# A change to a kernel

A Trainium2 kernel in Tile for eight cores. Each change is traced through the code before it is run; then its result is given, and at the end why.

## The inputs

From the reference program:

~~~python
D_MODEL = 1024
BATCH = 1
SEQ = 256
DEPTH = 1
DEC_BATCH = 1
DEC_SEQ = 512
PAST_LEN = 128
GRID_W = 64
N_MEM = 256
ATT_HEADS = 8
ATT_KV_HEADS = 2
HEAD_DIM = 64
ATT_WIDTH = ATT_HEADS * HEAD_DIM
KV_WIDTH = ATT_KV_HEADS * HEAD_DIM
Q_BLOCK = 128
ROPE_THETA = 10000.0
ROPE_AXIS_DIM = HEAD_DIM // 2
CONV_WIDTH = D_MODEL - ATT_WIDTH
CONV_KSIZE = 31
MIX_WIDTH = ATT_WIDTH + CONV_WIDTH
IN_WIDTH = ATT_WIDTH + 2 * KV_WIDTH + 2 * CONV_WIDTH
MEM_HEADS = 4
MEM_HEAD_DIM = D_MODEL // MEM_HEADS
N_GROUPS = 4
EXPERTS_PER_GROUP = 8
N_EXPERTS = N_GROUPS * EXPERTS_PER_GROUP
TOP_K = 2
D_EXPERT = 256
LN_EPS = 1e-5
RMS_EPS = 1e-6
DEEPNORM_ALPHA = (2.0 * DEPTH) ** 0.25
DEEPNORM_BETA = (8.0 * DEPTH) ** -0.25
kernel_name = 'hybrid_bidir_encoder_gqa_conformer_hmoe'
~~~

The reference program's inputs, by name, type and shape, before any split over the cores:

~~~text
x_prompt: bfloat16 [1, 256, 1024]
x_sample: bfloat16 [1, 512, 1024]
mem_prompt: bfloat16 [1, 256, 1024]
mem_sample: bfloat16 [1, 256, 1024]
ln_in_g: bfloat16 [1024]
ln_in_b: bfloat16 [1024]
ln_mem_g: bfloat16 [1024]
ln_mem_b: bfloat16 [1024]
w_in: bfloat16 [1, 1024, 1792]
q_norm_g: bfloat16 [1, 64]
k_norm_g: bfloat16 [1, 64]
conv_w: bfloat16 [1, 31, 512]
conv_b: bfloat16 [1, 512]
conv_ln_g: bfloat16 [1, 512]
conv_ln_b: bfloat16 [1, 512]
w_mix_out: bfloat16 [1, 1024, 1024]
ln1_g: bfloat16 [1, 1024]
ln1_b: bfloat16 [1, 1024]
w_cq: bfloat16 [1, 1024, 1024]
w_ck: bfloat16 [1, 1024, 1024]
w_cv: bfloat16 [1, 1024, 1024]
w_co: bfloat16 [1, 1024, 1024]
ln2_g: bfloat16 [1, 1024]
ln2_b: bfloat16 [1, 1024]
w_router_g: bfloat16 [1, 1024, 4]
b_router_g: bfloat16 [1, 4]
w_router_e: bfloat16 [1, 4, 1024, 8]
b_router_e: bfloat16 [1, 4, 8]
w_e_gate: bfloat16 [1, 32, 1024, 256]
w_e_up: bfloat16 [1, 32, 1024, 256]
w_e_down: bfloat16 [1, 32, 256, 1024]
ln3_g: bfloat16 [1, 1024]
ln3_b: bfloat16 [1, 1024]
~~~

## The kernel

This version passes the check below. Parts that the changes do not touch are left out, as marked.

~~~python
from concourse.libnrt import PhysicalAddress, get_dma_mask_from_physical, logical_to_physical_core_id
import ml_dtypes
import numpy as np
from concourse import mybir
import concourse.bass as bass
BF = mybir.dt.bfloat16
F = mybir.dt.float32
I32 = mybir.dt.int32
A = mybir.AluOpType
AF = mybir.ActivationFunctionType
X = mybir.AxisListType.X
G8 = [list(range(8))]
ALPHA = 2.0 ** 0.25
NS = 48
MW = 448
W = 158
MESH = ("core_a", "core_b", "hbm")
def input_shard_spec():
    return {
        "w_ck": (None, None, MESH),
        "w_cv": (None, None, MESH),
        "mem_prompt": (None, MESH, None),
        "mem_sample": (None, MESH, None),
    }
# ... lines 25 to 46 left out
def kernel(tc, ins, outs):
    nc = tc.nc
    V, S, Gp, T = nc.vector, nc.scalar, nc.gpsimd, nc.tensor
    pid = nc.partition_id()
# ... lines 51 to 53 left out
    xp, xs = ins["x_prompt"][0], ins["x_sample"][0]
    def act(out, in_, func=AF.Identity, **kw):
        return S.activation(out, in_, func, **kw)
    def a2a(dst, src, how, pat):
        with tc.collective(replica_groups=G8, shared_outs=[dst], sems=1) as cc:
            (recv,) = cc.sems
            cc.remote_dma_broadcast_einops(dst, src, remote_sem=recv, **{how: pat})
            cc.wait_inc(recv, 16, acquire=[dst])
    import contextlib
    with contextlib.ExitStack() as es:
        cp = es.enter_context(tc.sbuf_pool(name="cp", bufs=1))
# ... lines 65 to 69 left out
        def bank(dt=F, tag=None):
            tag = tag or ("s" if dt is F else "t")
            return pps[tag].tile([128, 512 if dt is F else 1024], dt, tag="b", name="bk")
        def fill(n, src):
            pw = bank(tag="s")
            for _ in range(n):
                T.matmul(pw[:, 0:src.shape[1]], lhsT=wu[:, 0:128], rhs=src, start=True, stop=True)
        tctr = [0]
        def st(shape, dt, name=None):
            tctr[0] += 1
            return cp.tile(shape, dt, name=f"{name or 't'}{tctr[0]}", tag=f"{name or 't'}{tctr[0]}")
        e2_cm = tc.sbuf_pool(name="e2", bufs=1, side="right")
        e2 = e2_cm.__enter__()
        ep_cm = tc.sbuf_pool(name="ep", bufs=1)
        ep = ep_cm.__enter__()
        xa = ep.tile([128, 1024], BF, name="xa")
        xb = ep.tile([96, 1024], BF, name="xb")
        cst = cp.tile([128, 480], BF, name="cst")
        tab = cp.tile([128, 132], F, name="tab")
        vr = cp.tile([72, 128], BF, name="vr")
        cwr = cp.tile([124, 128], BF, name="cwr")
        qg = cp.tile([128, 2, 64], BF, name="qg")
        mh = cp.tile([128, 16], F, name="mh")
        V.memset(xa[32:64, :], 0.0)
        V.memset(xb[0:32, :], 0.0)
        V.memset(mh[:], -0.5)
        row = {}
        r = 0
        vecs = ["ln_in_g", "ln_in_b", "ln_mem_g", "ln_mem_b", "ln1_g", "ln1_b", "ln2_g", "ln2_b",
                "conv_ln_g", "conv_ln_b"]
        for n in vecs:
            row[n] = r
            r += 4 if n.startswith("conv") else 8
        def load_vec(eng, n):
            v = ins[n]
            v = v[0] if len(v.shape) == 2 else v
            k = v.shape[0] // 128
            eng.dma_start(out=vr[row[n]:row[n] + k, :], in_=v.rearrange("(k p) -> k p", p=128))
        wq = ep.tile([128, 8, 768], BF, name="wq")
        wc = ep.tile([128, 8, 1024], BF, name="wc")
        wck = ep.tile([128, 8, 128], BF, name="wck")
        wcv = ep.tile([128, 8, 128], BF, name="wcv")
        wm = wp.tile([128, 8, 1024], BF, name="wm")
        wcq = wp.tile([128, 8, 1024], BF, name="wcq")
        w_in = ins["w_in"][0].rearrange("(k p) n -> p k n", p=128)
        w_mix = ins["w_mix_out"][0]
        Y = nc.sync
        S.dma_start(out=xb[32:64, :], in_=ins["mem_prompt"][0])
        Y.dma_start(out=xa[64:128, :], in_=xs[bass.ds(pid * 64, 64), :])
        S.dma_start(out=xb[64:96, :], in_=ins["mem_sample"][0])
        Y.dma_start(out=xa[0:32, :], in_=xp[bass.ds(pid * 32, 32), :])
        Gp.dma_start(out=xa[32:47, :], in_=xp[bass.ds((pid * 32 + 32) % 256, 15), :])
        Gp.dma_start(out=xa[49:64, :], in_=xs[bass.ds((pid * 64 + 497) % 512, 15), :])
        Gp.dma_start(out=xb[0:15, :], in_=xp[bass.ds((pid * 32 + 241) % 256, 15), :])
        Gp.dma_start(out=xb[15:30, :], in_=xs[bass.ds((pid * 64 + 64) % 512, 15), :])
        S.dma_start(out=cst[:], in_=cst_d[:, :])
        load_vec(S, vecs[0])
        load_vec(S, vecs[1])
        S.dma_start(out=cwr[:], in_=ins["conv_w"][0].rearrange("t (c p) -> (t c) p", p=128))
        Y.dma_start(out=tab[:], in_=tab_d[bass.ds(pid, 1)].rearrange("o p c -> (o p) c"))
        load_vec(S, vecs[2])
        load_vec(S, vecs[3])
        S.dma_start(out=qg[:, 0, :], in_=ins["q_norm_g"][:, :].to_broadcast([128, 64]))
        S.dma_start(out=qg[:, 1, :], in_=ins["k_norm_g"][:, :].to_broadcast([128, 64]))
        cvb = cp.tile([1, 512], BF, name="cvb")
        wr = cp.tile([128, 8, 36], BF, name="wr")
        br = cp.tile([1, 36], BF, name="br")
        g3 = cp.tile([128, 1024], BF, name="g3")
        b3 = cp.tile([128, 1024], BF, name="b3")
        for i in range(0, 8, 2):
            Y.dma_start(out=wq[:, i:i + 2, :], in_=w_in[:, i:i + 2, 0:768])
        Y.dma_start(out=wck[:], in_=ins["w_ck"][0].rearrange("(k p) n -> p k n", p=128))
        Y.dma_start(out=wcv[:], in_=ins["w_cv"][0].rearrange("(k p) n -> p k n", p=128))
        for i in range(0, 8, 2):
            Y.dma_start(out=wc[:, i:i + 2, :], in_=w_in[:, i:i + 2, 768:1792])
        for n in vecs[4:]:
            load_vec(Y, n)
        Y.dma_start(out=cvb[:], in_=ins["conv_b"][0:1, :])
        def gate(t, src):
            V.tensor_copy(t, src)
        def gate_p(t, src):
            Gp.tensor_copy(t, src)
        def loads_1():
            gate(wm[:, :, 0:1], kvT[:, 0:8].unsqueeze(2))
            for h in range(2):
                Y.dma_start(out=wm[64 * h:64 * h + 64, 0:4, :],
                            in_=w_mix[256 * h:256 * h + 256, :].rearrange("(i d) n -> d i n", d=64))
            for i in range(4, 8, 2):
                Y.dma_start(out=wm[:, i:i + 2, :], in_=w_mix.rearrange("(k p) n -> p k n", p=128)[:, i:i + 2, :])
        def loads_2():
            gate_p(wcq[:, :, 0:1], mkv[:, 512:520].unsqueeze(2))
            gate_p(wr[:, :, 0:1], mkv[:, 512:520].unsqueeze(2))
            gate_p(g3[:, 0:1], mkv[:, 512:513])
            gate_p(b3[:, 0:1], mkv[:, 512:513])
            gate_p(br[0:1, 0:36], mkv[0:1, 512:548])
            for i in range(0, 8, 2):
                Y.dma_start(out=wcq[:, i:i + 2, :], in_=ins["w_cq"][0].rearrange("(k p) n -> p k n", p=128)[:, i:i + 2, :])
            for i in range(0, 8, 2):
                Y.dma_start(out=wco[:, i:i + 2, :], in_=ins["w_co"][0].rearrange("(k p) n -> p k n", p=128)[:, i:i + 2, :])
            Y.dma_start(out=wr[:, :, 0:4], in_=ins["w_router_g"][0].rearrange("(k p) g -> p k g", p=128))
            for g in range(4):
                Y.dma_start(out=wr[:, :, 4 + 8 * g:12 + 8 * g], in_=ins["w_router_e"][0, g].rearrange("(k p) e -> p k e", p=128))
            Y.dma_start(out=br[:, 0:4], in_=ins["b_router_g"][0:1, :])
            Y.dma_start(out=br[:, 4:36], in_=ins["b_router_e"].rearrange("o g e -> o (g e)"))
            Y.dma_start(out=g3[:], in_=ins["ln3_g"][:, :].to_broadcast([128, 1024]))
            Y.dma_start(out=b3[:], in_=ins["ln3_b"][:, :].to_broadcast([128, 1024]))
        ident, tri, iota, ones = cst[:, 0:128], cst[:, 128:256], cst[:, 256:352], cst[:, 352:480]
        identf = cp.tile([128, 128], F, name="identf")
        V.tensor_copy(identf[:], ident)
        wu = cp.tile([128, 512], BF, name="wu")
        V.memset(wu[:], 0.0)
        wu2 = cp.tile([128, 512], BF, name="wu2")
        V.memset(wu2[:], 0.0)
        def warm_after(n, src):
            S.copy(wu2[0:src.shape[0], 0:1], src)
            fill(n, wu2[:])
        warm = cp.tile([1, 2], F, name="warm")
        act(warm[:], mh[0:1, 0:2], AF.Tanh)
        vT = cp.tile([128, 32], F, name="vT")
        vT2 = cp.tile([128, 40], F, name="vT2")
        cwT = cp.tile([128, 124], F, name="cwT")
        hcl = cp.tile([128, 8], F, name="hcl")
        fill(18, wu[:])
        pv = bank(BF)
        T.transpose(pv[:, 0:124], cwr[:], ident[0:124, 0:124])
        V.tensor_scalar(out=cwT[:], in0=pv[:, 0:124], scalar1=0.5, scalar2=None, op0=A.mult)
        pv = bank(BF)
# ... lines 197 to 199 left out
        dg = e2.tile([128, 124, 128], BF, name="dg")
        def diag_pool(i0, i1, after):
            Gp.tensor_copy(dg[:, i0:i0 + 1, 0:1], after.unsqueeze(2))
            Gp.affine_select(out=dg[:, i0:i1, :], in_=cwT[:, i0:i1].unsqueeze(2).broadcast_to([128, i1 - i0, 128]),
                             pattern=[[0, i1 - i0], [-1, 128]], compare_op=A.is_equal, fill=0.0, base=0, channel_multiplier=1)
        def diags(E, i0, i1, after):
            (S.copy if E is S else E.tensor_copy)(dg[:, i0:i1, 0:1], after.unsqueeze(2))
            for i in range(i0, i1):
                if E is S:
                    S.mul(dg[:, i, :], ident, cwT[:, i:i + 1])
                else:
                    E.tensor_scalar(out=dg[:, i, :], in0=ident, scalar1=cwT[:, i:i + 1], scalar2=None, op0=A.mult)
        def late_vecs():
            pv = bank(BF)
            T.transpose(pv[:, 0:72], vr[:], ident[0:72, 0:72])
            V.tensor_copy(vT2[:], pv[:, 32:72])
            V.tensor_scalar(out=hcl[:], in0=vT2[:, 32:40], scalar1=0.5 / ALPHA, scalar2=None, op0=A.mult)
        def vt(n, k):
            c = row[n] + k
            return vT[:, c:c + 1] if c < 32 else vT2[:, c - 32:c - 31]
        def ln(halves, n, dst, eps=1e-5, after=None, warm=0):
            p = n
            s6 = st([128, 12], F, "s6")
            if after is not None:
                V.tensor_copy(s6[0:p, 0:12:6], after)
            for i, hf in enumerate(halves):
                V.bn_stats(out=s6[0:p, 6 * i:6 * i + 6], in_=hf)
                if warm and i == 0:
                    warm_after(warm, s6[0:p, 0:1])
            mv = st([128, 2], F, "mv")
            V.bn_aggr(out=mv[0:p, :], in_=s6[0:p, :])
            ve = st([128, 1], F, "ve")
            V.tensor_scalar(out=ve[0:p, :], in0=mv[0:p, 1:2], scalar1=eps, scalar2=None, op0=A.add)
            rs = st([128, 1], F, "rs")
            Gp.tensor_tensor(out=rs[0:p, :], in0=ve[0:p, :], in1=mh[0:p, 0:1], op=A.pow)
            if dst is None:
                return mv, rs
            nm = st([128, 1], F, "nm")
            V.scalar_tensor_tensor(out=nm[0:p, :], in0=mv[0:p, 0:1], scalar=-1.0, in1=rs[0:p, :], op0=A.mult, op1=A.mult)
            act(dst[0:p, 512:1024], halves[1], scale=rs[0:p, :], bias=nm[0:p, :])
            V.tensor_scalar(out=dst[0:p, 0:512], in0=halves[0], scalar1=mv[0:p, 0:1], scalar2=rs[0:p, :],
                            op0=A.subtract, op1=A.mult)
            return mv, rs
        def tevac(i, out, in_, gname, bname, k):
            if i % 2:
                act(out, in_, scale=vt(gname, k), bias=vt(bname, k))
            else:
                V.tensor_scalar(out=out, in0=in_, scalar1=vt(gname, k), scalar2=vt(bname, k), op0=A.mult, op1=A.add)
        xha = ep.tile([128, 1024], F, name="xha")
        xhb = ep.tile([96, 1024], F, name="xhb")
        hT = ep.tile([128, 8, W], BF, name="hT")
        hTa = cp.tile([128, 8, 128], BF, name="hTa")
        mT = ep.tile([128, 8, 64], BF, name="mT")
# ... lines 253 to 258 left out
        tA = cp.tile([128, 2, 64], F, name="tA")
        tB = cp.tile([128, 2, 32, 2], F, name="tB")
# ... lines 261 to 275 left out
        def rope(z, nh, ti, out_ap, nm):
            sq = ep.tile([128, nh, 64], F, name="sq" + nm, tag="rt" + nm)
            act(sq[:], z, AF.Square)
            ss = ep.tile([128, nh], F, name="ss" + nm)
            V.reduce_sum(out=ss[:], in_=sq[:], axis=X)
            V.tensor_scalar(out=ss[:], in0=ss[:], scalar1=1.0 / 64, scalar2=1e-6, op0=A.mult, op1=A.add)
            rs = ep.tile([128, nh], F, name="rs" + nm)
            Gp.tensor_tensor(out=rs[:], in0=ss[:], in1=mh[:, 0:nh], op=A.pow)
            zn = ep.tile([128, nh, 64], F, name="zn" + nm)
            t2 = ep.tile([128, nh, 32, 2], F, name="t2" + nm, tag="rt" + nm)
            zv = zn[:].rearrange("p h (i o) -> p h i o", o=2)
            V.tensor_tensor(out=zn[:], in0=z, in1=rs[:].unsqueeze(2).broadcast_to([128, nh, 64]), op=A.mult)
            parts = [(V, 0, nh)] if nh == 2 else [(V, 0, 8)]
            for E, a, b in parts:
                n = b - a
                for o in range(2):
                    E.tensor_tensor(out=t2[:, a:b, :, o], in0=zv[:, a:b, :, 1 - o],
                                    in1=tB[:, ti, :, o].unsqueeze(1).broadcast_to([128, n, 32]), op=A.mult)
                E.tensor_tensor(out=zn[:, a:b], in0=zn[:, a:b], in1=tA[:, ti, :].unsqueeze(1).broadcast_to([128, n, 64]), op=A.mult)
                for h0 in (0, 4)[:1 if nh == 2 else 2]:
                    h1 = min(b, h0 // 4 * 4 + 4)
                    if h1 <= h0:
                        continue
                    dst = out_ap[:, h0:h1] if nh == 2 else out_ap[:, h0 // 4, h0 % 4:h0 % 4 + h1 - h0]
                    E.tensor_tensor(out=dst, in0=zn[:, h0:h1], in1=t2[:, h0:h1].rearrange("p h i o -> p h (i o)"), op=A.add)
            return sq, rs
        fill(3, wu[:])
        ln([xb[:, 0:512], xb[:, 512:1024]], 96, xhb, after=xha[0:96, 0:2])
        for k in range(8):
            T.transpose(pb[k // 4][:, (k % 4) * 96:(k % 4 + 1) * 96], xhb[:, k * 128:(k + 1) * 128], identf[0:96, 0:96])
        kr = ep.tile([128, 2, 64], BF, name="kr")
        vv = ep.tile([128, 128], BF, name="vv")
        with tc.high_priority(offset=400):
            rope(zk[:, 0:128].rearrange("p (h d) -> p h d", d=64), 2, 1, kr[:], "k")
        S.copy(vv[:], zk[:, 128:256])
        pk = bank(BF)
        T.transpose(pk[:, 128:256], vv[:], ident)
        fill(2, wu[:])
        T.transpose(pk[:, 0:128], kr[:].rearrange("p h d -> p (h d)"), ident)
        kvT = ep.tile([128, 256], BF, name="kvT")
        with tc.high_priority(offset=400):
            V.tensor_copy(kvT[:], pk[:, 0:256])
        kva = e2.tile([128, 8, 2, 128], BF, name="kva")
        mTa = ep.tile([128, 8, 512], BF, name="mTa")
        kvav = kva[:].rearrange("p r a t -> p r (a t)")
        fill(7, wu[:])
        for k in (0, 4, 1, 5, 2, 6, 3, 7):
            tevac(k // 4, mT[:, k, :], pb[k // 4][:, k % 4 * 96 + 32:k % 4 * 96 + 96], "ln_mem_g", "ln_mem_b", k)
        hl = ep.tile([128, 8, 30], F, name="hl")
        for b in range(2):
            k0 = row["ln_in_g"] + 4 * b
            V.tensor_tensor(out=hl[:, 4 * b:4 * b + 4], in0=pb[b][:, 0:384].rearrange("p (k c) -> p k c", c=96)[:, :, 0:30],
                            in1=vT[:, k0:k0 + 4].unsqueeze(2).broadcast_to([128, 4, 30]), op=A.mult)
        for o in range(2):
            V.tensor_tensor(out=hT[:, :, 143 * o:143 * o + 15], in0=hl[:, :, 15 * o:15 * o + 15],
                            in1=vT[:, row["ln_in_b"]:row["ln_in_b"] + 8].unsqueeze(2).broadcast_to([128, 8, 15]), op=A.add)
        loads_1()
        with tc.collective(replica_groups=G8, shared_outs=[kvav, mTa[:]], sems=2) as cc:
            r1, r2 = cc.sems
            cc.remote_dma_broadcast_einops(kvav, kvT[:], remote_sem=r1, repeat="R p f -> S p R f")
            cc.remote_dma_broadcast_einops(mTa[:], mT[:].rearrange("p k t -> p (k t)"), remote_sem=r2, repeat="R p f -> S p R f")
            qs = ep.tile([128, 4, 2, 64], BF, name="qs")
            sqq, rsq = rope(zq[:].rearrange("p (h d) -> p h d", d=64), 8, 0, qs[:].rearrange("p i g d -> p g i d"), "q")
            diags(S, 20, 34, sqq[:].rearrange("p h d -> p (h d)")[:, 0:14])
            diags(V, 34, 44, hl[:, 0, 0:10])
            for i in range(44, 124, 10):
                diag_pool(i, i + 10, rsq[:, 0:1])
            cc.wait_inc(r1, 16, acquire=[kvav])
            cc.wait_inc(r2, 16, acquire=[mTa[:]])
        late_vecs()
        uT = e2.tile([128, 4, W], BF, name="uT")
        for c in range(4):
# ... lines 348 to 352 left out
            th = ep.tile([128, W], F, name=f"th{c}")
            act(th[:], pz[:, W:2 * W], AF.Tanh, scale=0.5)
            V.scalar_tensor_tensor(out=uT[:, c, :], in0=th[:], scalar=1.0, in1=pz[:, 0:W], op0=A.add, op1=A.mult)
        for s0, c2 in ((0, 128), (47, 129), (64, 128), (143, 129)):
            V.tensor_scalar(out=uT[:, :, s0:s0 + 15], in0=uT[:, :, s0:s0 + 15], scalar1=tab[:, c2:c2 + 1],
                            scalar2=None, op0=A.mult)
        pq = bank(BF)
        for i in range(4):
            T.transpose(pq[:, i * 128:(i + 1) * 128], qs[:, i].rearrange("p g d -> p (g d)"), ident)
        qTs = e2.tile([128, 4, 64], BF, name="qTs")
        qTp = e2.tile([128, 4, 32], BF, name="qTp")
        pqv = pq[:, 0:512].rearrange("p (i t) -> p i t", t=128)
        S.copy(qTs[:], pqv[:, :, 64:128])
        V.tensor_copy(qTp[:], pqv[:, :, 0:32])
        vTs = e2.tile([128, 8, 64], BF, name="vTs")
        vTp = e2.tile([128, 8, 32], BF, name="vTp")
        V.tensor_copy(vTs[:], kva[:, :, 1, 64:128])
        V.tensor_copy(vTp[:], kva[:, :, 1, 0:32])
        pvs = bank(BF)
        for j in range(4):
            T.transpose(pvs[:, j * 128:(j + 1) * 128], vTs[:, 2 * j:2 * j + 2, :].rearrange("p r t -> p (r t)"), ident)
        for j in range(2):
            T.transpose(pvs[:, (4 + j) * 128:(5 + j) * 128], vTp[:, 4 * j:4 * j + 4, :].rearrange("p r t -> p (r t)"), ident)
        vs = e2.tile([128, 6, 128], BF, name="vs")
        V.tensor_copy(vs[:].rearrange("p j d -> p (j d)"), pvs[:, 0:768])
        catT = cp.tile([128, 8, 128], BF, name="catT")
        Gp.memset(catT[:, 0:4, 32:64], 0.0)
        pat = bank(tag="h")
        patv = pat[:].rearrange("p (i t) -> p i t", t=128)
        def softmax(ps, n, scale, nm):
            m = st([128, 1], F, "m")
            V.reduce_max(out=m[:], in_=ps, axis=X)
            V.tensor_scalar(out=m[:], in0=m[:], scalar1=-scale, scalar2=None, op0=A.mult)
            sm = st([128, 1], F, "sm")
            P = e2.tile([128, n], BF, name="P" + nm)
            act(P[:], ps, AF.Exp, scale=scale, bias=m[:], accum_out=sm[:])
            V.reciprocal(sm[:], sm[:])
            V.tensor_scalar(out=P[:], in0=P[:], scalar1=sm[:], scalar2=None, op0=A.mult)
            return P
        U = []
# ... lines 393 to 395 left out
        uS, uP, uPT = {}, {}, {}
        def att_S(u):
            g, pr = U[u]
            sl = slice(64 * g, 64 * g + 64)
            ps = bank()
            if pr < 2:
                n = 512
                T.matmul(ps[:], lhsT=qTs[sl, 2 * pr:2 * pr + 2, :].rearrange("p i t -> p (i t)"), rhs=kva[sl, :, 0, 64:128], start=True, stop=True)
            else:
                n = 256
                T.matmul(ps[:, 0:256], lhsT=qTp[sl].rearrange("p i t -> p (i t)"), rhs=kva[sl, :, 0, 0:32], start=True, stop=True)
            uP[u] = softmax(ps[:, 0:n], n, 0.125, f"{g}{pr}")
        def att_T(u):
            g, pr = U[u]
            nj = 4 if pr < 2 else 2
            pt = bank(BF)
            for j in range(nj):
                T.transpose(pt[:, j * 128:(j + 1) * 128], uP[u][:, j * 128:(j + 1) * 128], ident)
            PT = e2.tile([128, nj * 128], BF, name=f"PT{g}{pr}")
            if pr % 2:
                S.copy(PT[:], pt[:, 0:nj * 128])
            else:
                V.tensor_copy(PT[:], pt[:, 0:nj * 128])
            uPT[u] = PT
        def att_PV(u):
            g, pr = U[u]
            sl = slice(64 * g, 64 * g + 64)
            j0, nj = (0, 4) if pr < 2 else (4, 2)
            dst = patv[sl, 2 * pr:2 * pr + 2, 64:128] if pr < 2 else patv[sl, :, 0:32]
            for j in range(nj):
                T.matmul(dst, lhsT=vs[:, j0 + j, sl], rhs=uPT[u][:, j * 128:(j + 1) * 128], start=j == 0, stop=j == nj - 1)
        for u in range(3):
            att_S(u)
        mkv = e2.tile([128, 1024], BF, name="mkv")
        mv8 = mTa[:].rearrange("p r (k s t) -> p r k s t", k=8, s=2)
        pK = [bank(), bank()]
        for s in range(2):
            for k in range(8):
                T.matmul(pK[s][:, 0:256], lhsT=wck[:, k, :], rhs=mv8[:, :, k, s, :], start=k == 0, stop=k == 7)
            V.tensor_copy(mkv[:, s * 256:(s + 1) * 256], pK[s][:, 0:256])
        pV = bank()
        for s in range(2):
            for k in range(8):
                T.matmul(pV[:, s * 256:(s + 1) * 256], lhsT=wcv[:, k, :], rhs=mv8[:, :, k, s, :], start=k == 0, stop=k == 7)
        mvT = e2.tile([128, 512], BF, name="mvT")
        S.copy(mvT[:], pV[:])
        pV2 = bank(BF)
        for j in range(4):
            T.transpose(pV2[:, j * 128:(j + 1) * 128], mvT[:, j * 128:(j + 1) * 128], ident)
        S.copy(mkv[:, 512:1024], pV2[:, 0:512])
        pc = bank(tag="h")
        T.matmul(pc[:], lhsT=ones[0:1, :], rhs=cvb[:], start=True, stop=False, skip_group_check=True)
        def conv(i0, i1):
            for i in range(i0, min(i1, 124)):
                t, c = i // 4, i % 4
                T.matmul(pc[:, c * 128:(c + 1) * 128], lhsT=uT[:, c, t:t + 128], rhs=dg[:, i, :],
                         start=False, stop=i == 123, skip_group_check=True)
        for u in range(6):
            att_T(u)
            if u < 3:
                att_S(u + 3)
            conv(16 * u, 16 * u + 16)
            att_PV(u)
        V.tensor_scalar(out=catT[:, 0:4, 64:128], in0=patv[:, :, 64:128], scalar1=1 / ALPHA, scalar2=None, op0=A.mult)
        S.mul(catT[:, 0:4, 0:32], patv[:, :, 0:32], 1 / ALPHA)
        conv(96, 124)
        pst.__exit__(None, None, None)
        mkva = wp.tile([128, 8, 1024], BF, name="mkva")
        a2a(mkva[:], mkv[:], "repeat", "R p f -> S p R f")
        ep_cm.__exit__(None, None, None)
        lp = es.enter_context(tc.sbuf_pool(name="lp", bufs=1, reuse_waits="tile"))
        wco = lp.tile([128, 8, 1024], BF, name="wco")
        eg = lp.tile([128, 4, 8, 256], BF, name="eg")
        eu = lp.tile([128, 4, 8, 256], BF, name="eu")
        ed = lp.tile([128, 4, 2, 1024], BF, name="ed")
        gate_p(wco[:, :, 0:1], mkv[:, 512:520].unsqueeze(2))
        for t in (eg, eu, ed):
            gate_p(t[:, :, 0, 0:1], mkv[:, 512:516].unsqueeze(2))
        loads_2()
        for g in range(4):
            nc.sync.dma_start(out=eg[:, g], in_=ins["w_e_gate"][0, bass.ds(pid + 8 * g, 1)].rearrange("o (k p) n -> p (o k) n", p=128))
            nc.sync.dma_start(out=eu[:, g], in_=ins["w_e_up"][0, bass.ds(pid + 8 * g, 1)].rearrange("o (k p) n -> p (o k) n", p=128))
        for g in range(4):
            nc.sync.dma_start(out=ed[:, g], in_=ins["w_e_down"][0, bass.ds(pid + 8 * g, 1)].rearrange("o (k p) n -> p (o k) n", p=128))
        cs = cp.tile([128, 12], F, name="cs")
        V.bn_stats(out=cs[:, 0:6], in_=pc[:])
        V.bn_aggr(out=cs[:, 6:8], in_=cs[:, 0:6])
        V.tensor_scalar(out=cs[:, 8:9], in0=cs[:, 7:8], scalar1=1e-5, scalar2=None, op0=A.add)
        Gp.tensor_tensor(out=cs[:, 9:10], in0=cs[:, 8:9], in1=mh[:, 0:1], op=A.pow)
        V.scalar_tensor_tensor(out=cs[:, 10:11], in0=cs[:, 6:7], scalar=-1.0, in1=cs[:, 9:10], op0=A.mult, op1=A.mult)
        xcn = e2.tile([128, 512], BF, name="xcn")
        act(xcn[:], pc[:], scale=cs[:, 9:10], bias=cs[:, 10:11])
        pct = [bank(BF), bank(BF)]
        for c in range(4):
            T.transpose(pct[c % 2][:, c // 2 * 128:(c // 2 + 1) * 128], xcn[:, c * 128:(c + 1) * 128], ident)
        xc = e2.tile([128, 4, 128], F, name="xc")
        thc = e2.tile([128, 4, 128], F, name="thc")
        for c in range(4):
            V.tensor_scalar(out=xc[:, c, :], in0=pct[c % 2][:, c // 2 * 128:(c // 2 + 1) * 128], scalar1=hcl[:, c:c + 1],
                            scalar2=hcl[:, 4 + c:5 + c], op0=A.mult, op1=A.add)
            act(thc[:, c, :], xc[:, c, :], AF.Tanh, scale=ALPHA)
            V.scalar_tensor_tensor(out=catT[:, 4 + c, :], in0=thc[:, c, :], scalar=1.0, in1=xc[:, c, :], op0=A.add, op1=A.mult)
        def project(lT, w, resT, order=range(8)):
            ps = [bank(tag="h"), bank(tag="h")]
            for n in range(2):
                for k in order:
                    T.matmul(ps[n][:], lhsT=lT[:, k, :], rhs=w[:, k, n * 512:(n + 1) * 512], start=k == order[0], stop=False,
                             skip_group_check=True)
                for k in range(4):
                    T.matmul(ps[n][:, k * 128:(k + 1) * 128], lhsT=resT[:, 4 * n + k, :], rhs=ident, start=False, stop=k == 3,
                             skip_group_check=True)
            return ps
        def norm_T(ps, gname, bname, nm):
            xh = cp.tile([128, 1024], BF, name="xh" + nm)
            ln([ps[0][:], ps[1][:]], 128, xh, eps=1e-5 / ALPHA ** 2, warm=9)
            hTn = cp.tile([128, 8, 128], BF, name="hT" + nm)
            pt = [bank(BF), bank(BF)]
            for k in range(8):
                T.transpose(pt[k % 2][:, k // 2 * 128:(k // 2 + 1) * 128], xh[:, k * 128:(k + 1) * 128], ident)
            for k in range(8):
                tevac(k, hTn[:, k, :], pt[k % 2][:, k // 2 * 128:(k // 2 + 1) * 128], gname, bname, k)
            return xh, hTn, hTn
        e2_cm.__exit__(None, None, None)
        ps = project(catT, wm, hTa)
        _, h1T, h1Ta = norm_T(ps, "ln1_g", "ln1_b", "1")
        qc = cp.tile([128, 8, 128], BF, name="qc")
        for hh in range(2):
            pq = bank()
            for m in range(4):
                mm = hh * 4 + m
                for k in range(8):
                    T.matmul(pq[:, m * 128:(m + 1) * 128], lhsT=wcq[:, k, mm * 128:(mm + 1) * 128], rhs=h1T[:, k, :],
                             start=k == 0, stop=k == 7)
            if hh:
                S.copy(qc[:, 4:8, :].rearrange("p m t -> p (m t)"), pq[:])
            else:
                V.tensor_copy(qc[:, 0:4, :].rearrange("p m t -> p (m t)"), pq[:])
        Kv = mkva[:, :, 0:512].rearrange("p r (s m) -> p r s m", s=2)
        Vv = mkva[:, :, 512:1024].rearrange("p r (s j d) -> p r s j d", s=2, j=2)
        xoT = cp.tile([128, 8, 128], BF, name="xoT")
        Gp.memset(xoT[:, :, 32:64], 0.0)
        pxo = [bank(tag="h"), bank(tag="h")]
        pxv = [p[:].rearrange("p (c t) -> p c t", t=128) for p in pxo]
        for ti in range(3):
            ps = bank()
            if ti < 2:
                units = [(2 * ti + i, 64 * i, 64) for i in range(2)]
# ... lines 543 to 556 left out
            P = cp.tile([128, 256], BF, name=f"Pc{ti}")
# ... lines 558 to 563 left out
            PT = cp.tile([128, 256], BF, name=f"PTc{ti}")
# ... lines 565 to 575 left out
        ps = project(xoT, wco, h1Ta)
        xh2, h2T, h2Ta = norm_T(ps, "ln2_g", "ln2_b", "2")
        wp_cm.__exit__(None, None, None)
        mp = es.enter_context(tc.sbuf_pool(name="mp", bufs=1, reuse_waits="tile"))
        fp = es.enter_context(tc.sbuf_pool(name="fp", bufs=1, side="right", reuse_waits="tile"))
        pl = bank()
        for k in range(8):
            T.matmul(pl[:, 0:36], lhsT=h2T[:, k, :], rhs=wr[:, k, :], start=k == 0, stop=False)
        T.matmul(pl[:, 0:36], lhsT=ones[0:1, :], rhs=br[:], start=False, stop=True)
        gm = cp.tile([128, 4], F, name="gm")
        V.reduce_max(out=gm[:, 0:1], in_=pl[:, 0:4], axis=X)
        V.tensor_scalar(out=gm[:, 1:2], in0=gm[:, 0:1], scalar1=-1.0, scalar2=None, op0=A.mult)
        eg4 = cp.tile([128, 4], F, name="eg4")
        act(eg4[:], pl[:, 0:4], AF.Exp, bias=gm[:, 1:2], accum_out=gm[:, 2:3])
        oh = cp.tile([128, 4], F, name="oh")
        V.tensor_scalar(out=oh[:], in0=pl[:, 0:4], scalar1=gm[:, 0:1], scalar2=None, op0=A.is_ge)
        em = cp.tile([128, 4, 8], F, name="em")
        V.tensor_tensor(out=em[:], in0=pl[:, 4:36].rearrange("p (g e) -> p g e", e=8),
                        in1=oh[:].unsqueeze(2).broadcast_to([128, 4, 8]), op=A.mult)
        el = cp.tile([128, 8], F, name="el")
        V.reduce_sum(out=el[:], in_=em[:].rearrange("p g e -> p e g"), axis=X)
        t8 = cp.tile([128, 8], F, name="t8")
        V.max(out=t8[:], in_=el[:])
        nv = cp.tile([128, 4], F, name="nv")
        V.tensor_scalar(out=nv[:, 0:1], in0=t8[:, 0:1], scalar1=-1.0, scalar2=None, op0=A.mult)
        ee = cp.tile([128, 8], F, name="ee")
        act(ee[:], el[:], AF.Exp, bias=nv[:, 0:1])
        M = cp.tile([128, 8], F, name="M")
        V.tensor_scalar(out=M[:], in0=el[:], scalar1=t8[:, 1:2], scalar2=tab[:, 130:131], op0=A.is_ge, op1=A.mult)
        Mb = cp.tile([128, 8], BF, name="Mb")
# ... lines 606 to 609 left out
        pos = cp.tile([128, 8], F, name="pos")
        V.tensor_scalar(out=pos[:], in0=M[:], scalar1=-1000.0, scalar2=1000.0, op0=A.mult, op1=A.add)
        V.tensor_tensor(out=pos[:], in0=pos[:], in1=pp8[:, 0:8], op=A.add)
        sel = [cp.tile([128, 8, NS], BF, name=f"sel{i}") for i in range(2)]
        def mksel(i):
            V.tensor_tensor(out=sel[i][:], in0=iota[:, i * NS:(i + 1) * NS].unsqueeze(1).broadcast_to([128, 8, NS]),
                            in1=pos[:].unsqueeze(2).broadcast_to([128, 8, NS]), op=A.is_equal)
        mksel(0)
        cnt = cp.tile([128, 1], F, name="cnt")
        V.reduce_max(out=cnt[:], in_=pp8[:, 8:16], axis=X)
        gid = cp.tile([128, 4], F, name="gid")
        gidb = cp.tile([128, 128], BF, name="gidb")
        V.tensor_tensor(out=gid[:], in0=oh[:], in1=iota[:, 0:4], op=A.mult)
        gidr = cp.tile([128, 1], F, name="gidr")
        V.reduce_sum(out=gidr[:], in_=gid[:], axis=X)
        V.tensor_scalar(out=gidb[:], in0=ones, scalar1=gidr[:], scalar2=None, op0=A.mult)
        def moe_pass(i, yr, pool, mid=None):
            msg = pool.tile([128, 8, MW], BF, name=f"msg{i}", tag="m_msg")
# ... lines 628 to 642 left out
            rm = pool.tile([128, 8, MW], BF, name=f"rm{i}", tag=f"m_rm{i}")
            a2a(rm[:], msg[:], "rearrange", "R p S f -> S p R f")
            rmv = rm[:, :, 0:9 * NS].rearrange("p r (k j c) -> p k j r c", k=9, j=3)
            gd = pool.tile([128, 3, 8, 16], BF, name=f"gd{i}")
            V.tensor_copy(gd[:], rmv[:, 8])
            gdf = gd[:].rearrange("p j r c -> p (j r c)")
            H = pool.tile([128, 4, 2, 384], BF, name=f"H{i}", tag=f"m_H{i}")
            if mid:
                mid(rm, 0)
            for e in range(4):
                if mid and e == 2:
                    mid(rm, 1)
                for f in range(2):
# ... lines 656 to 659 left out
                    th = pool.tile([128, 384], F, name=f"th{i}{e}{f}", tag=f"mth{i}{f}")
                    act(th[:], p1[:, 0:384], AF.Tanh, scale=0.5)
                    V.scalar_tensor_tensor(out=th[:], in0=th[:], scalar=1.0, in1=p1[:, 0:384], op0=A.add, op1=A.mult)
                    um = pool.tile([128, 384], F, name=f"um{i}{e}{f}", tag=f"mum{i}{f}")
                    V.scalar_tensor_tensor(out=um[:], in0=gdf, scalar=float(e), in1=p2[:, 0:384], op0=A.is_equal, op1=A.mult)
                    V.tensor_tensor(out=H[:, e, f, :], in0=th[:], in1=um[:], op=A.mult)
            y = pool.tile([128, 3, 1024], BF, name=f"y{i}", tag=f"m_y{i}")
# ... lines 667 to 684 left out
        yr = [fp.tile([128, 3, 1024], BF, name=f"yr{i}") for i in range(2)]
        oall = fp.tile([128, 2, 7, 512], BF, name="oall")
        ex = fp.tile([128, 1024], BF, name="ex")
        V.memset(ex[:], 0.0)
        state = {}
        def mid(rm, ph):
            if ph == 0:
                fl = cp.tile([1, 1], F, name="fl")
                fi = cp.tile([1, 1], I32, name="fi")
# ... lines 694 to 696 left out
                wt = cp.tile([128, 8], F, name="wt")
                V.scalar_tensor_tensor(out=wt[:], in0=ee[:], scalar=1.0, in1=M[:], op0=A.mult, op1=A.mult)
                dn = cp.tile([128, 2], F, name="dn")
# ... lines 700 to 704 left out
                swT = [mp.tile([128, 3, 128], BF, name=f"swT{i}") for i in range(2)]
                for i in range(2):
                    sw = mp.tile([128, 3, 8, 16], BF, name=f"sw{i}")
# ... lines 708 to 710 left out
                    for j in range(3):
                        T.transpose(pt[:, j * 128:(j + 1) * 128], sw[:, j].rearrange("p r c -> p (r c)"), ident)
                    V.tensor_copy(swT[i][:].rearrange("p j t -> p (j t)"), pt[:, 0:384])
                Gp.memset(oall[:], 0.0)
                state["flag"], state["swT"] = flag, swT
                return
# ... lines 717 to 725 left out
        swT = state["swT"]
        ps = [bank(tag="h"), bank(tag="h")]
        for n in range(2):
            T.matmul(ps[n][:], lhsT=ident, rhs=ex[:, n * 512:(n + 1) * 512], start=True, stop=False, skip_group_check=True)
            for k in range(4):
                T.matmul(ps[n][:, k * 128:(k + 1) * 128], lhsT=h2Ta[:, 4 * n + k, :], rhs=ident, start=False, stop=False,
                         skip_group_check=True)
        for n in range(2):
            for j in range(3):
                T.matmul(ps[n][:], lhsT=swT[0][:, j, :], rhs=yr[0][:, j, n * 512:(n + 1) * 512], start=False,
                         stop=j == 2, skip_group_check=True)
        mv, rs = ln([ps[0][:], ps[1][:]], 128, None, eps=1e-5 / ALPHA ** 2)
        of = fp.tile([128, 1024], F, name="of")
        ob = [fp.tile([128, 512], BF, name=f"ob{n}") for n in range(2)]
        rows = (slice(64, 128), slice(0, 32))
        with tc.collective(replica_groups=G8, shared_outs=[oall[:, 0], oall[:, 1]], sems=2) as cc:
            for n in range(2):
                c = slice(n * 512, (n + 1) * 512)
                V.scalar_tensor_tensor(out=of[:, c], in0=ps[n][:], scalar=mv[:, 0:1], in1=g3[:, c], op0=A.subtract, op1=A.mult)
                V.scalar_tensor_tensor(out=ob[n][:], in0=of[:, c], scalar=rs[:], in1=b3[:, c], op0=A.mult, op1=A.add)
            for arm in tc.SwitchCoreId([mybir.EngineType.Pool], n=128):
                me = arm.logical % 8
                base = arm.logical - me
# ... lines 749 to 755 left out
                else:
                    pa = PhysicalAddress.from_phys(dst, node_id=arm.node_id_4)
                    mask = get_dma_mask_from_physical(arm.pa.phys, dst)
                    for n in range(2):
                        for sl in rows:
                            cc.remote_dma(oall[sl, n, me - 1], ob[n][sl, :], remote_sem=cc.sems[n], pid=pa.pnc,
                                          routing_id=pa.rid, dma_engine_mask=mask)
        for n in range(2):
            c = slice(n * 512, (n + 1) * 512)
            for eng, o, sl, q in ((nc.sync, outs[1][0], rows[0], 64), (nc.scalar, outs[0][0], rows[1], 32)):
                eng.dma_start(out=o[0:q, c], in_=ob[n][sl, :])
        for n in range(2):
            c = slice(n * 512, (n + 1) * 512)
            for eng, o, sl, q in ((nc.sync, outs[1][0], rows[0], 64), (nc.scalar, outs[0][0], rows[1], 32)):
                eng.dma_start(out=o.rearrange("(r t) f -> t r f", t=q)[:, 1:8, c], in_=oall[sl, n])
~~~

## The check

Each version is built for the chip and then run in the instruction-level simulator with its race detector on. The run must end, and the outputs must be finite and agree with the reference within bounds. A version can fail by a data race, a semaphore race, a deadlock, NaN or inf, wrong values, a read of memory that it has not written, or a refusal by the build. The simulator fills memory that was never written with NaN and refuses most reads of bytes that still belong to an earlier tile. Tile gives a tile its slot at its first write; tiles of one tag take their slots in the order in which the code first writes them, while other ready work may be reordered; a deadlock over slots is found when the kernel is built.

## Change 1, to the kernel above

~~~diff
--- before.py
+++ after.py
@@ -107,8 +107,8 @@
             eng.dma_start(out=vr[row[n]:row[n] + k, :], in_=v.rearrange("(k p) -> k p", p=128))
         wq = ep.tile([128, 8, 768], BF, name="wq")
         wc = ep.tile([128, 8, 1024], BF, name="wc")
-        wck = ep.tile([128, 8, 128], BF, name="wck")
-        wcv = ep.tile([128, 8, 128], BF, name="wcv")
+        wck = e2.tile([128, 8, 128], BF, name="wck")
+        wcv = e2.tile([128, 8, 128], BF, name="wcv")
         wm = wp.tile([128, 8, 1024], BF, name="wm")
         wcq = wp.tile([128, 8, 1024], BF, name="wcq")
         w_in = ins["w_in"][0].rearrange("(k p) n -> p k n", p=128)
@@ -156,16 +156,14 @@
                             in_=w_mix[256 * h:256 * h + 256, :].rearrange("(i d) n -> d i n", d=64))
             for i in range(4, 8, 2):
                 Y.dma_start(out=wm[:, i:i + 2, :], in_=w_mix.rearrange("(k p) n -> p k n", p=128)[:, i:i + 2, :])
+            gate(wcq[:, :, 0:1], kvT[:, 0:8].unsqueeze(2))
+            for i in range(0, 8, 2):
+                Y.dma_start(out=wcq[:, i:i + 2, :], in_=ins["w_cq"][0].rearrange("(k p) n -> p k n", p=128)[:, i:i + 2, :])
         def loads_2():
-            gate_p(wcq[:, :, 0:1], mkv[:, 512:520].unsqueeze(2))
             gate_p(wr[:, :, 0:1], mkv[:, 512:520].unsqueeze(2))
             gate_p(g3[:, 0:1], mkv[:, 512:513])
             gate_p(b3[:, 0:1], mkv[:, 512:513])
             gate_p(br[0:1, 0:36], mkv[0:1, 512:548])
-            for i in range(0, 8, 2):
-                Y.dma_start(out=wcq[:, i:i + 2, :], in_=ins["w_cq"][0].rearrange("(k p) n -> p k n", p=128)[:, i:i + 2, :])
-            for i in range(0, 8, 2):
-                Y.dma_start(out=wco[:, i:i + 2, :], in_=ins["w_co"][0].rearrange("(k p) n -> p k n", p=128)[:, i:i + 2, :])
             Y.dma_start(out=wr[:, :, 0:4], in_=ins["w_router_g"][0].rearrange("(k p) g -> p k g", p=128))
             for g in range(4):
                 Y.dma_start(out=wr[:, :, 4 + 8 * g:12 + 8 * g], in_=ins["w_router_e"][0, g].rearrange("(k p) e -> p k e", p=128))
@@ -316,7 +314,7 @@
         with tc.high_priority(offset=400):
             V.tensor_copy(kvT[:], pk[:, 0:256])
         kva = e2.tile([128, 8, 2, 128], BF, name="kva")
-        mTa = ep.tile([128, 8, 512], BF, name="mTa")
+        mTa = e2.tile([128, 8, 512], BF, name="mTa")
         kvav = kva[:].rearrange("p r a t -> p r (a t)")
         fill(7, wu[:])
         for k in (0, 4, 1, 5, 2, 6, 3, 7):
@@ -337,8 +335,7 @@
             qs = ep.tile([128, 4, 2, 64], BF, name="qs")
             sqq, rsq = rope(zq[:].rearrange("p (h d) -> p h d", d=64), 8, 0, qs[:].rearrange("p i g d -> p g i d"), "q")
             diags(S, 20, 34, sqq[:].rearrange("p h d -> p (h d)")[:, 0:14])
-            diags(V, 34, 44, hl[:, 0, 0:10])
-            for i in range(44, 124, 10):
+            for i in range(34, 124, 10):
                 diag_pool(i, i + 10, rsq[:, 0:1])
             cc.wait_inc(r1, 16, acquire=[kvav])
             cc.wait_inc(r2, 16, acquire=[mTa[:]])
@@ -364,17 +361,23 @@
         pqv = pq[:, 0:512].rearrange("p (i t) -> p i t", t=128)
         S.copy(qTs[:], pqv[:, :, 64:128])
         V.tensor_copy(qTp[:], pqv[:, :, 0:32])
+        ep_cm.__exit__(None, None, None)
+        lp = es.enter_context(tc.sbuf_pool(name="lp", bufs=1, reuse_waits="tile"))
+        wco = lp.tile([128, 8, 1024], BF, name="wco")
+        for i in range(0, 8, 2):
+            Y.dma_start(out=wco[:, i:i + 2, :], in_=ins["w_co"][0].rearrange("(k p) n -> p k n", p=128)[:, i:i + 2, :])
         vTs = e2.tile([128, 8, 64], BF, name="vTs")
         vTp = e2.tile([128, 8, 32], BF, name="vTp")
         V.tensor_copy(vTs[:], kva[:, :, 1, 64:128])
         V.tensor_copy(vTp[:], kva[:, :, 1, 0:32])
-        pvs = bank(BF)
-        for j in range(4):
-            T.transpose(pvs[:, j * 128:(j + 1) * 128], vTs[:, 2 * j:2 * j + 2, :].rearrange("p r t -> p (r t)"), ident)
-        for j in range(2):
-            T.transpose(pvs[:, (4 + j) * 128:(5 + j) * 128], vTp[:, 4 * j:4 * j + 4, :].rearrange("p r t -> p (r t)"), ident)
         vs = e2.tile([128, 6, 128], BF, name="vs")
-        V.tensor_copy(vs[:].rearrange("p j d -> p (j d)"), pvs[:, 0:768])
+        def v_rows():
+            pvs = bank(BF)
+            for j in range(4):
+                T.transpose(pvs[:, j * 128:(j + 1) * 128], vTs[:, 2 * j:2 * j + 2, :].rearrange("p r t -> p (r t)"), ident)
+            for j in range(2):
+                T.transpose(pvs[:, (4 + j) * 128:(5 + j) * 128], vTp[:, 4 * j:4 * j + 4, :].rearrange("p r t -> p (r t)"), ident)
+            V.tensor_copy(vs[:].rearrange("p j d -> p (j d)"), pvs[:, 0:768])
         catT = cp.tile([128, 8, 128], BF, name="catT")
         Gp.memset(catT[:, 0:4, 32:64], 0.0)
         pat = bank(tag="h")
@@ -424,77 +427,88 @@
             dst = patv[sl, 2 * pr:2 * pr + 2, 64:128] if pr < 2 else patv[sl, :, 0:32]
             for j in range(nj):
                 T.matmul(dst, lhsT=vs[:, j0 + j, sl], rhs=uPT[u][:, j * 128:(j + 1) * 128], start=j == 0, stop=j == nj - 1)
-        for u in range(3):
-            att_S(u)
         mkv = e2.tile([128, 1024], BF, name="mkv")
+        mvT = e2.tile([128, 512], BF, name="mvT")
         mv8 = mTa[:].rearrange("p r (k s t) -> p r k s t", k=8, s=2)
-        pK = [bank(), bank()]
-        for s in range(2):
-            for k in range(8):
-                T.matmul(pK[s][:, 0:256], lhsT=wck[:, k, :], rhs=mv8[:, :, k, s, :], start=k == 0, stop=k == 7)
-            V.tensor_copy(mkv[:, s * 256:(s + 1) * 256], pK[s][:, 0:256])
-        pV = bank()
-        for s in range(2):
-            for k in range(8):
-                T.matmul(pV[:, s * 256:(s + 1) * 256], lhsT=wcv[:, k, :], rhs=mv8[:, :, k, s, :], start=k == 0, stop=k == 7)
-        mvT = e2.tile([128, 512], BF, name="mvT")
-        S.copy(mvT[:], pV[:])
-        pV2 = bank(BF)
-        for j in range(4):
-            T.transpose(pV2[:, j * 128:(j + 1) * 128], mvT[:, j * 128:(j + 1) * 128], ident)
-        S.copy(mkv[:, 512:1024], pV2[:, 0:512])
+        def mem_k():
+            pK = bank()
+            for s in range(2):
+                for k in range(8):
+                    T.matmul(pK[:, s * 256:(s + 1) * 256], lhsT=wck[:, k, :], rhs=mv8[:, :, k, s, :], start=k == 0, stop=k == 7)
+            V.tensor_copy(mkv[:, 0:512], pK[:])
+        def mem_v():
+            pV = bank()
+            for s in range(2):
+                for k in range(8):
+                    T.matmul(pV[:, s * 256:(s + 1) * 256], lhsT=wcv[:, k, :], rhs=mv8[:, :, k, s, :], start=k == 0, stop=k == 7)
+            S.copy(mvT[:], pV[:])
+        def mem_vt():
+            pV2 = bank(BF)
+            for j in range(4):
+                T.transpose(pV2[:, j * 128:(j + 1) * 128], mvT[:, j * 128:(j + 1) * 128], ident)
+            S.copy(mkv[:, 512:1024], pV2[:, 0:512])
         pc = bank(tag="h")
-        T.matmul(pc[:], lhsT=ones[0:1, :], rhs=cvb[:], start=True, stop=False, skip_group_check=True)
         def conv(i0, i1):
-            for i in range(i0, min(i1, 124)):
+            if i0 == 0:
+                T.matmul(pc[:], lhsT=ones[0:1, :], rhs=cvb[:], start=True, stop=False, skip_group_check=True)
+            for i in range(i0, i1):
                 t, c = i // 4, i % 4
                 T.matmul(pc[:, c * 128:(c + 1) * 128], lhsT=uT[:, c, t:t + 128], rhs=dg[:, i, :],
                          start=False, stop=i == 123, skip_group_check=True)
-        for u in range(6):
+        cs = cp.tile([128, 12], F, name="cs")
+        xcn = e2.tile([128, 512], BF, name="xcn")
+        xc = e2.tile([128, 4, 128], F, name="xc")
+        thc = e2.tile([128, 4, 128], F, name="thc")
+        def conv_norm():
+            V.bn_stats(out=cs[:, 0:6], in_=pc[:])
+            V.bn_aggr(out=cs[:, 6:8], in_=cs[:, 0:6])
+            V.tensor_scalar(out=cs[:, 8:9], in0=cs[:, 7:8], scalar1=1e-5, scalar2=None, op0=A.add)
+            Gp.tensor_tensor(out=cs[:, 9:10], in0=cs[:, 8:9], in1=mh[:, 0:1], op=A.pow)
+            V.scalar_tensor_tensor(out=cs[:, 10:11], in0=cs[:, 6:7], scalar=-1.0, in1=cs[:, 9:10], op0=A.mult, op1=A.mult)
+            act(xcn[:], pc[:], scale=cs[:, 9:10], bias=cs[:, 10:11])
+        def conv_act():
+            pct = [bank(BF), bank(BF)]
+            for c in range(4):
+                T.transpose(pct[c % 2][:, c // 2 * 128:(c // 2 + 1) * 128], xcn[:, c * 128:(c + 1) * 128], ident)
+            for c in range(4):
+                V.tensor_scalar(out=xc[:, c, :], in0=pct[c % 2][:, c // 2 * 128:(c // 2 + 1) * 128], scalar1=hcl[:, c:c + 1],
+                                scalar2=hcl[:, 4 + c:5 + c], op0=A.mult, op1=A.add)
+                act(thc[:, c, :], xc[:, c, :], AF.Tanh, scale=ALPHA)
+                V.scalar_tensor_tensor(out=catT[:, 4 + c, :], in0=thc[:, c, :], scalar=1.0, in1=xc[:, c, :], op0=A.add, op1=A.mult)
+        for u in range(3):
+            att_S(u)
+        conv(0, 16)
+        v_rows()
+        conv(16, 32)
+        for u, (a, b) in enumerate(((32, 60), (60, 90), (90, 124))):
             att_T(u)
-            if u < 3:
-                att_S(u + 3)
-            conv(16 * u, 16 * u + 16)
+            att_S(u + 3)
+            conv(a, b)
             att_PV(u)
+        conv_norm()
+        att_T(3)
+        mem_k()
+        att_PV(3)
+        att_T(4)
+        mem_v()
+        att_PV(4)
+        mem_vt()
+        conv_act()
+        att_T(5)
+        att_PV(5)
         V.tensor_scalar(out=catT[:, 0:4, 64:128], in0=patv[:, :, 64:128], scalar1=1 / ALPHA, scalar2=None, op0=A.mult)
         S.mul(catT[:, 0:4, 0:32], patv[:, :, 0:32], 1 / ALPHA)
-        conv(96, 124)
         pst.__exit__(None, None, None)
         mkva = wp.tile([128, 8, 1024], BF, name="mkva")
         a2a(mkva[:], mkv[:], "repeat", "R p f -> S p R f")
-        ep_cm.__exit__(None, None, None)
-        lp = es.enter_context(tc.sbuf_pool(name="lp", bufs=1, reuse_waits="tile"))
-        wco = lp.tile([128, 8, 1024], BF, name="wco")
         eg = lp.tile([128, 4, 8, 256], BF, name="eg")
         eu = lp.tile([128, 4, 8, 256], BF, name="eu")
-        ed = lp.tile([128, 4, 2, 1024], BF, name="ed")
-        gate_p(wco[:, :, 0:1], mkv[:, 512:520].unsqueeze(2))
-        for t in (eg, eu, ed):
+        for t in (eg, eu):
             gate_p(t[:, :, 0, 0:1], mkv[:, 512:516].unsqueeze(2))
         loads_2()
         for g in range(4):
             nc.sync.dma_start(out=eg[:, g], in_=ins["w_e_gate"][0, bass.ds(pid + 8 * g, 1)].rearrange("o (k p) n -> p (o k) n", p=128))
             nc.sync.dma_start(out=eu[:, g], in_=ins["w_e_up"][0, bass.ds(pid + 8 * g, 1)].rearrange("o (k p) n -> p (o k) n", p=128))
-        for g in range(4):
-            nc.sync.dma_start(out=ed[:, g], in_=ins["w_e_down"][0, bass.ds(pid + 8 * g, 1)].rearrange("o (k p) n -> p (o k) n", p=128))
-        cs = cp.tile([128, 12], F, name="cs")
-        V.bn_stats(out=cs[:, 0:6], in_=pc[:])
-        V.bn_aggr(out=cs[:, 6:8], in_=cs[:, 0:6])
-        V.tensor_scalar(out=cs[:, 8:9], in0=cs[:, 7:8], scalar1=1e-5, scalar2=None, op0=A.add)
-        Gp.tensor_tensor(out=cs[:, 9:10], in0=cs[:, 8:9], in1=mh[:, 0:1], op=A.pow)
-        V.scalar_tensor_tensor(out=cs[:, 10:11], in0=cs[:, 6:7], scalar=-1.0, in1=cs[:, 9:10], op0=A.mult, op1=A.mult)
-        xcn = e2.tile([128, 512], BF, name="xcn")
-        act(xcn[:], pc[:], scale=cs[:, 9:10], bias=cs[:, 10:11])
-        pct = [bank(BF), bank(BF)]
-        for c in range(4):
-            T.transpose(pct[c % 2][:, c // 2 * 128:(c // 2 + 1) * 128], xcn[:, c * 128:(c + 1) * 128], ident)
-        xc = e2.tile([128, 4, 128], F, name="xc")
-        thc = e2.tile([128, 4, 128], F, name="thc")
-        for c in range(4):
-            V.tensor_scalar(out=xc[:, c, :], in0=pct[c % 2][:, c // 2 * 128:(c // 2 + 1) * 128], scalar1=hcl[:, c:c + 1],
-                            scalar2=hcl[:, 4 + c:5 + c], op0=A.mult, op1=A.add)
-            act(thc[:, c, :], xc[:, c, :], AF.Tanh, scale=ALPHA)
-            V.scalar_tensor_tensor(out=catT[:, 4 + c, :], in0=thc[:, c, :], scalar=1.0, in1=xc[:, c, :], op0=A.add, op1=A.mult)
         def project(lT, w, resT, order=range(8)):
             ps = [bank(tag="h"), bank(tag="h")]
             for n in range(2):
@@ -516,6 +530,10 @@
                 tevac(k, hTn[:, k, :], pt[k % 2][:, k // 2 * 128:(k // 2 + 1) * 128], gname, bname, k)
             return xh, hTn, hTn
         e2_cm.__exit__(None, None, None)
+        lp2 = es.enter_context(tc.sbuf_pool(name="lp2", bufs=1, reuse_waits="tile"))
+        ed = lp2.tile([128, 4, 2, 1024], BF, name="ed")
+        for g in range(4):
+            nc.sync.dma_start(out=ed[:, g], in_=ins["w_e_down"][0, bass.ds(pid + 8 * g, 1)].rearrange("o (k p) n -> p (o k) n", p=128))
         ps = project(catT, wm, hTa)
         _, h1T, h1Ta = norm_T(ps, "ln1_g", "ln1_b", "1")
         qc = cp.tile([128, 8, 128], BF, name="qc")
@@ -735,14 +753,14 @@
                 T.matmul(ps[n][:], lhsT=swT[0][:, j, :], rhs=yr[0][:, j, n * 512:(n + 1) * 512], start=False,
                          stop=j == 2, skip_group_check=True)
         mv, rs = ln([ps[0][:], ps[1][:]], 128, None, eps=1e-5 / ALPHA ** 2)
-        of = fp.tile([128, 1024], F, name="of")
+        of = fp.tile([128, 512], F, name="of")
         ob = [fp.tile([128, 512], BF, name=f"ob{n}") for n in range(2)]
         rows = (slice(64, 128), slice(0, 32))
         with tc.collective(replica_groups=G8, shared_outs=[oall[:, 0], oall[:, 1]], sems=2) as cc:
             for n in range(2):
                 c = slice(n * 512, (n + 1) * 512)
-                V.scalar_tensor_tensor(out=of[:, c], in0=ps[n][:], scalar=mv[:, 0:1], in1=g3[:, c], op0=A.subtract, op1=A.mult)
-                V.scalar_tensor_tensor(out=ob[n][:], in0=of[:, c], scalar=rs[:], in1=b3[:, c], op0=A.mult, op1=A.add)
+                V.scalar_tensor_tensor(out=of[:], in0=ps[n][:], scalar=mv[:, 0:1], in1=g3[:, c], op0=A.subtract, op1=A.mult)
+                V.scalar_tensor_tensor(out=ob[n][:], in0=of[:], scalar=rs[:], in1=b3[:, c], op0=A.mult, op1=A.add)
             for arm in tc.SwitchCoreId([mybir.EngineType.Pool], n=128):
                 me = arm.logical % 8
                 base = arm.logical - me
~~~

### Trace

1. Hunks in order.
 a. `wck`, `wcv` move from pool `ep` to `e2` (2 KiB per partition each).
 b. `loads_1` gains the `wcq` gate (V, from `kvT`) and its four loads; `loads_2` loses the `wcq` gate and loads, and the `wco` loads.
 c. `mTa` (8 KiB) moves from `ep` to `e2`.
 d. `diags(V, 34, 44, ...)` goes; the Pool loop starts at 34.
 e. `ep` closes and `lp` opens right after the `qTs`/`qTp` copies; `wco` is loaded there, ungated; `pvs` becomes `v_rows`.
 f. Memory K/V becomes `mem_k`, `mem_v`, `mem_vt`; both halves of K share one PSUM bank; the conv bias matmul moves into `conv`; the conv norm becomes two functions; the attention loop is reordered.
 g. `ed` leaves `lp` for a new pool `lp2`, opened after `e2` closes, ungated.
 h. `of` shrinks to [128, 512] and is reused for both halves.

2. Does closing `ep` early leave a later reader of an `ep` tile? The `ep` tiles printed are xa, xb, wq, wc, xha, xhb, hT, mT, rope's tiles, kr, vv, kvT, hl, qs and th. Their last uses: `wc` and `hT` belong to the projection whose results reach `uT` (lines 348 to 352 left out, but in the loop before the close); `th` feeds `uT`; `qs` feeds the four transposes into `pq`, above the close; `kvT` is read by the two gates and by the broadcast; `rsq` and `sqq` are read by the diagonals inside the collective; `hl` by the two `hT` adds. After the close the new code reads `vTs`, `vTp`, `kva`, `vs`, `uT`, `dg`, `wck`, `wcv`, `mTa`, all from `e2`. The three tiles that would have been read late are exactly those that were moved. Nothing printed reads `ep` after its exit.

3. Can the ungated `wco` DMA overwrite `ep` bytes still in use? The pool is opened with `reuse_waits="tile"`, and the first write of `wco` is the Y DMA, so that DMA carries the waits on the releases of the overlapped tiles. Those releases depend on all accessors, the remote broadcasts out of `kvT` and `mT` among them. The removed `gate_p(wco[:, :, 0:1], mkv[...])` delayed the load, and its data was overwritten by the load anyway. Can the wait be circular? Everything it waits for (transposes from `qs`, tanh, the projections, the sends) stands earlier in the code, and none needs a later Y DMA: `cvb` and the vectors are issued before. No cycle there.

4. `wcq`: gate `V.tensor_copy(wcq[:, :, 0:1], kvT[:, 0:8].unsqueeze(2))`, [128,8,1] to [128,8,1], bf16 in SBUF. `kvT` is written by the copy from `pk` before `loads_1()` is called. The four loads i = 0, 2, 4, 6 cover all eight k. The first reader is the `qc` matmul, later. `wcq` lives in `wp`, which closes after the cross attention. Closed.

5. Diagonals: range(34, 124, 10) gives 34, 44, ..., 114; the blocks end at 44, 54, ..., 124. S covers 20 to 33. Indices 0 to 19 are in left-out lines, untouched by the diff. For block 34 the gate writes `dg[:, 34:35, 0:1]` and `affine_select` then overwrites 34 to 43: `cwT` on the diagonal, 0 elsewhere, the product of ident and `cwT`. GpSimd touches only SBUF here. Same values.

6. Conv by hand: `conv(0, 16)` first issues the bias matmul with start=True on all 512 columns of `pc`, then i = 0 to 15 with start=False; next 16 to 31, then 32 to 59, 60 to 89, 90 to 123. All 124 taps once, stop at 123. The bias clears the bank's bits once and sets them for every column, so each tap adds. Interleaved groups write other banks (`pat`, s and t tiles), so no second start hits `pc`. `conv_norm` follows the last tap. Is `hcl` ready for `conv_act`? `late_vecs()` ran earlier in the code.

7. K in one bank: pK[:, 0:256] with k = 0..7, then pK[:, 256:512] with start at k = 0. The second start clears bits over the whole 2 KiB bank, and the question is whether it harms the first half. The Trainium skill's PSUM page says only the bits are cleared, not the data; the first half is finished and nothing accumulates on it again. 512 fp32 fill one bank exactly. `V.tensor_copy(mkv[:, 0:512], pK[:])` writes the layout that `Kv` splits as s, m. Correct.

8. Who writes all of `mkv` before the a2a? `mem_k` gives 0:512, `mem_vt` 512:1024 through `mvT` from `mem_v`; all three are called before the a2a. The order is `mem_k`, `mem_v`, `mem_vt`. The gates in `loads_2` and on eg and eu read 512 onward afterwards, with `e2` still open.

9. Attention units: `att_S` 0, 1, 2, then u = 0: T0, S3, PV0; u = 1: T1, S4, PV1; u = 2: T2, S5, PV2; then T3, PV3, T4, PV4, T5, PV5. Each PV has its PT, and `vs` is filled by `v_rows()` between the first two convs. The scalings into `catT` come after PV5.

10. PSUM slots. First writes for tag h: `pc` in `conv(0, 16)`, then `pat` in PV0, the former order. Each s or t tile of the new functions has its readers in the same function, and outside `conv_act` its release does not depend on a later first write of that tag. `conv_act` takes two t tiles together, as `norm_T` does; `mem_vt`'s tile is released by its S copy ahead of it. The bank counts are in left-out lines, but `pK` now needs one s bank where two were held. `pst` closes later than all of these and its definition is left out; the functions moved in front of it use tags that also serve after it. No slot cycle follows.

11. Space: `ep` loses 12 KiB and `e2` gains 12 KiB, so while both are open the sum is unchanged. While `lp` and `e2` are open, `lp` falls from 64 to 48 KiB and `e2` rises by 12, a net fall of 4. Afterwards `lp` plus `lp2` is 64 KiB as before, and `fp` is 2 KiB smaller. Pool nesting: `ep` closes before `lp` opens on its side; `e2` is a right-side pool and `lp2` goes on top of `lp`. No growth in any phase.

12. `ed` in `lp2`: where it overlays former `e2` or `ep` bytes, its first DMA carries the tile waits. It may wait on the mkv send, which needs no later Y DMA: the a2a is earlier in the code and its peers have the same order. First reader is the expert down projection (left out), after the loads.

13. `mTa` in `e2` as a shared output: `e2` opens near the start, with no earlier tenant shown at those bytes, and `cc.wait_inc(r2, 16, acquire=[mTa[:]])` precedes `mem_k` and `mem_v`. The mv8 view's shape is unchanged.

14. `of` reuse: n = 1 writes `of` after n = 0's second op reads it, both on V, with Tile tracking the tile. `b3[:, c]` and `g3[:, c]` are still sliced; [128,512] shapes agree.

15. Weighing: no printed line gives a fault. The riskiest new access is the ungated `wco` DMA over just-closed `ep` bytes, closed by `reuse_waits="tile"` on `lp` and by every `ep` reader standing above the exit. What remains is the builder's handling of those waits and the left-out pool lines. The forecast is that the version passes.

Verdict before the run: it passes the check (chance of passing: 77 in 100).

### Result

The version passed the check.

## Why change 1 passed

A near version was refused by the build:

~~~text
ValueError: Not enough space for pool "lp" with 64 kb per partition, max_allocated=0 in MemoryType.SB. There was 54.625 kb per partition left
Pool allocated at kernel.py:413
~~~

From that version to this one:

~~~diff
--- before.py
+++ after.py
@@ -504,6 +504,5 @@
         eg = lp.tile([128, 4, 8, 256], BF, name="eg")
         eu = lp.tile([128, 4, 8, 256], BF, name="eu")
-        ed = lp.tile([128, 4, 2, 1024], BF, name="ed")
-        for t in (eg, eu, ed):
+        for t in (eg, eu):
             gate_p(t[:, :, 0, 0:1], mkv[:, 512:516].unsqueeze(2))
         loads_2()
@@ -511,6 +510,4 @@
             nc.sync.dma_start(out=eg[:, g], in_=ins["w_e_gate"][0, bass.ds(pid + 8 * g, 1)].rearrange("o (k p) n -> p (o k) n", p=128))
             nc.sync.dma_start(out=eu[:, g], in_=ins["w_e_up"][0, bass.ds(pid + 8 * g, 1)].rearrange("o (k p) n -> p (o k) n", p=128))
-        for g in range(4):
-            nc.sync.dma_start(out=ed[:, g], in_=ins["w_e_down"][0, bass.ds(pid + 8 * g, 1)].rearrange("o (k p) n -> p (o k) n", p=128))
         def project(lT, w, resT, order=range(8)):
             ps = [bank(tag="h"), bank(tag="h")]
@@ -534,4 +531,8 @@
             return xh, hTn, hTn
         e2_cm.__exit__(None, None, None)
+        lp2 = es.enter_context(tc.sbuf_pool(name="lp2", bufs=1, reuse_waits="tile"))
+        ed = lp2.tile([128, 4, 2, 1024], BF, name="ed")
+        for g in range(4):
+            nc.sync.dma_start(out=ed[:, g], in_=ins["w_e_down"][0, bass.ds(pid + 8 * g, 1)].rearrange("o (k p) n -> p (o k) n", p=128))
         ps = project(catT, wm, hTa)
         _, h1T, h1Ta = norm_T(ps, "ln1_g", "ln1_b", "1")
~~~

The place where the near version fails is the space left when `lp` opens while `e2` is still open. Moving `wck`, `wcv` and `mTa` into `e2` adds 2 + 2 + 8 = 12 KiB per partition there.

The near version still kept `ed` in `lp`. Its tiles `wco`, `eg`, `eu` and `ed` are 16 KiB each, together the 64 kb that the message names, against 54.625 kb left: 9.375 short.

The differing lines take `ed` out, so `lp` needs 48 and 6.625 remain. `ed` returns in `lp2`, opened only after `e2_cm.__exit__(None, None, None)` has given back the space of `e2`; its 16 KiB then join the 48 in `lp`, the old 64.

By difference, the kernel before the change had 54.625 + 12 = 66.625 kb for its 64; what protected it was that the three tiles lay in `ep`, which was closed before `lp` opened. No message shown gives that figure.

The deciding rule comes from the message: a pool's total must fit in what the pools still open leave. The early close of `ep` leaves no printed late reader of an `ep` tile: those that would have read `wck`, `wcv` and `mTa` there now find them in `e2`. As for the bytes, `reuse_waits="tile"` likely orders the first DMA into `wco` and `ed` behind earlier tenants; no run isolates that wait.

On a chip. No chip run of this version is shown, and a pass in the simulator leaves that open.

The trace in hindsight. The forecast was right. Step 11 decided it: it set `lp` at 48 against 64 and `e2` at plus 12, a net fall of 4, and the near version's refusal shows the 64 does not fit beside the larger `e2`. Step 2 closed the other risk by listing the readers of `ep`. Step 15 named the `wco` load as riskiest; the only refusal shown, that of the near version, is over space. The pass settles step 10's doubt about the PSUM slots and steps 3 and 12 on the waits, as far as the simulator goes. Steps 2, 5 and 10 rested in part on left-out lines.

To carry over. When tiles move into a pool that stays open while another pool opens, add both pools' totals at that moment; a tile needed only later can go in a pool opened after the first closes, as `ed` does.
